# A change to a kernel

A Trainium2 kernel in raw Bass. Each change is traced through the code before it is run; then its result is given, and at the end why.

## The inputs

From the reference program:

~~~python
D_MODEL = 1024
BATCH = 1
SEQ = 1024
DEPTH = 2
GRID_W = 64
CTX_LEN = 256
HEAD_DIM = 64
ROPE_THETA = 10000.0
EPS = 1e-6
Q_BLOCK = 128
NEG_INF = -1e30
ATTN_SCALE = HEAD_DIM ** -0.5
A_HEADS = 8
A_KV_HEADS = 2
B_HEADS = 8
B_KV_HEADS = 2
B_WINDOW = 128
C_WIDTH = 512
C_CONV = 31
D_HEADS = 8
NA_KH = 8
NA_KW = 16
A_Q = A_HEADS * HEAD_DIM
A_KV = A_KV_HEADS * HEAD_DIM
B_Q = B_HEADS * HEAD_DIM
B_KV = B_KV_HEADS * HEAD_DIM
D_W = D_HEADS * HEAD_DIM
EVEN_WIDTHS = (A_Q, A_KV, A_KV, A_Q, B_Q, B_KV, B_KV, B_Q)
ODD_WIDTHS = (C_WIDTH, C_WIDTH, C_WIDTH, D_W, D_W, D_W, D_W)
EVEN_IN = sum(EVEN_WIDTHS)
ODD_IN = sum(ODD_WIDTHS)
EVEN_MIX = A_Q + B_Q
ODD_MIX = C_WIDTH + D_W
DEPTH_2 = 1
CHUNK = 64
N_MIXERS = 4
GLA_HEADS = 4
GLA_DK = (D_MODEL // 2) // GLA_HEADS
GLA_DV = D_MODEL // GLA_HEADS
GLA_GATE_RANK = 16
GLA_TAU = 16.0
GLA_IN = 2 * GLA_HEADS * GLA_DK + 2 * GLA_HEADS * GLA_DV + GLA_GATE_RANK
POOL_WINDOWS = (2, 4, 8, 16)
POOL_GROUPS = len(POOL_WINDOWS)
def setup_inputs(seed=0):
    out = dict(first_inputs(seed))
    for name, value in second_inputs(seed + 1).items():
        if name != "x":
            out[name + "_2"] = value
    return out
def setup_inputs(seed=0):
    import zlib
    import numpy as np
    out = dict(_drawn_inputs(seed))
    spreads = {}
    factors = {'mod_b': 3.976,
     'norm_g': 5.072,
     'a_q_gain': 8.0,
     'a_k_gain': 8.0,
     'b_sink': 8.0,
     'c_dw_b': 8.0,
     'c_ln_g': 7.54,
     'c_ln_b': 8.0,
     'd_rpb': 8.0,
     'ffn_norm_w_2': 4.266,
     'final_norm_w_2': 2.838,
     'gla_norm_w_2': 4.95,
     'ffn_conv_b_2': 4.321}
    for name, (base, spread) in spreads.items():
        noise = np.random.default_rng([zlib.crc32(name.encode()), seed]).standard_normal(out[name].shape)
        drawn = base * np.exp(spread * noise) if base else spread * noise
        out[name] = __import__('jax').numpy.asarray(drawn.astype(out[name].dtype))
    for name, factor in factors.items():
        out[name] = (out[name] * factor).astype(out[name].dtype)
    return out
~~~

## The kernel

This version passes the check below. Parts that the changes do not touch are left out, as marked.

~~~python
from contextlib import ExitStack
import concourse.bass as bass
from concourse import mybir
from concourse.alu_op_type import AluOpType as ALU
ACT = mybir.ActivationFunctionType
F32 = mybir.dt.float32
AX_X = mybir.AxisListType.X
P = 128
LAT, CTX, D = 1024, 256, 1024
TOK = LAT + CTX
KT = D // P
BANK = 512
SLOT = 3 * BANK
# ... lines 14 to 17 left out
GH, GDV, CHUNK, NCH = 4, 256, 64, LAT // 64
# ... lines 19 to 74 left out
def group_plan(sizes):
    items = [(g, j) for g, n in enumerate(sizes) for j in range(n)]
    first = [sum(sizes[:g]) for g in range(len(sizes) + 1)]
    steps = [dict() for _ in range(len(items) + 24)]
    at = -1
    for n, (g, j) in enumerate(items):
        steps[n]["F"] = n
        at = max(at + 1, first[g + 1] + 3)
        steps[at]["B"] = n
        steps[at + 2]["PV"] = n
        if j == 0:
            steps[first[g + 1]]["M0"] = g
            steps[first[g + 1] + 1]["M1"] = g
            steps[first[g + 1] + 1]["R0"] = g
            steps[first[g + 1] + 2]["R1"] = g
            steps[at]["NB"] = g
        if j == sizes[g] - 1:
            steps[at + 3]["OE"] = g
            steps[at + 5]["DEN"] = g
            steps[at + 7]["RC"] = g
            steps[at + 7]["MIX"] = g
            steps[at + 8]["OM"] = g
    while not steps[-1]:
        steps.pop()
    return items, first, steps
def program(nc, wall, wdown, wglr, wgate2, vec, xl_in, xc_in, consts, ropes, bmask, dmask, rpb, out):
    with ExitStack() as ctx:
# ... lines 102 to 116 left out
        DEC = sb("chunk_decay", [P, GH, NCH])
# ... lines 118 to 122 left out
        ps = ctx.enter_context(nc.psum_tensor("ps", [P, 8 * BANK], F32))
# ... lines 124 to 153 left out
        GKT = area(16384, 4, LAT)
# ... lines 155 to 159 left out
        STATE = area(40960, 2, GDV)
# ... lines 161 to 165 left out
        R_PS, KV_PS, O_PS, SSQ_PS = 0, 2 * BANK, 4 * BANK, 6 * BANK
        BLK, NBLK = 4, GH * NCH // 4
# ... lines 168 to 176 left out
        S1, S24, S3 = [v.rearrange("p (k m) -> p k m", k=4) for v in (XC[:, 1024:1536], XC[:, 1536:2048], area(40960, BANK))]
# ... lines 178 to 189 left out
        UP_FIRST = [0, 6 * BANK]
# ... lines 191 to 231 left out
        g_ready = sem("act_tiles_ready")
# ... lines 233 to 251 left out
        kv_ready = sem("chunk_kv_ready")
        st_ready = sem("state_ready")
# ... lines 254 to 317 left out
        S_T, NM_BC, PV_O, MISC = 0, 4 * BANK, 6 * BANK, 7 * BANK
# ... lines 319 to 357 left out
        D_TB = [4 * BANK, 5 * BANK]
# ... lines 359 to 374 left out
        TB, OB = 6 * BANK, 7 * BANK
        MROW = area(14336, MOD0 * P)[0:2, :]
        def mod_rows(m, n=1):
            q, r = divmod(m, 4)
            b = (TB if q == 3 else tile("mod0", "mod")[1] + q * BANK) + r * P
# ... lines 380 to 577 left out
        def _(pe):
# ... lines 579 to 690 left out
            def grid_attention(t_next):
                for s in range(2):
                    pe.wait_ge(ps_free[s], (t_next + 1 - s) // 2)
                def scores(u):
# ... lines 695 to 698 left out
                    for c, n in D_CHUNKS:
                        k0 = LAT if c == D_LOCAL else b0 + c
                        for a in range(2):
                            r = slice(64 * a, 64 * a + 64)
                            o = S_T + 2 * a * BANK + c
# ... lines 704 to 758 left out
            def soft_attention(at, t_next):
# ... lines 760 to 773 left out
                def fill(n):
# ... lines 775 to 779 left out
                    for half in range(2):
                        r = slice(64 * half, 64 * half + 64)
                        o = S_T + (2 * (n % 2) + half) * BANK
                        mm = pe.matmul(ps[:, o:o + BANK], QK[r, 4, kt * P:(kt + 1) * P], QK[r, 0:4, c0:c1],
# ... lines 784 to 786 left out
                for st, ahead in zip(at["plan"], at["plan"][1:] + [{}]):
# ... lines 788 to 801 left out
                    if "PV" in st:
# ... lines 803 to 809 left out
                        for kv in range(2):
                            for half in range(2):
                                r = slice(64 * half, 64 * half + 64)
                                o = PV_O + 256 * kv
                                heads = p[:, kv * BANK:(kv + 1) * BANK].rearrange("p (x a q) -> p x a q", x=2, a=2)[:, :, half, :]
                                mm = pe.matmul(ps[r, o:o + 256], VE[:, kt, 64 * kv:64 * kv + 64], heads,
                                               start=(j == 0 and kv == 0), stop=(j == len(groups[g]["keys"]) - 1),
# ... lines 817 to 861 left out
                    mm = pe.matmul(ps[:, o:o + 512], H[:, k, i * P:(i + 1) * P], W[:, :, k, :],
                                   start=(k == 0), stop=(k == KT - 1))
                mm.then_inc(ps_ready, 1)
            def layer_norm_sums():
                t, o = tile("od", "lnm")
                wait_slot(t)
                for j in range(4):
                    pe.wait_ge(conv_done, j + 1)
                    for c, n in lat:
                        mm = pe.matmul(ps[:, o + c:o + c + n], ONES, U[:, j, PAD + c:PAD + c + n], start=(j == 0), stop=(j == 3))
                mm.then_inc(ps_ready, 1)
            def layer_norm_squares():
                t, o = tile("od", "lnv")
                wait_slot(t)
                for j in range(4):
                    pe.wait_ge(sq_ready, SQ_BASE["ln"] + j + 1)
                    for c, n in lat:
                        mm = pe.matmul(ps[:, o + c:o + c + n], ONES, XC[:, c:c + n], start=(j == 0), stop=(j == 3))
                    if j < 3:
                        mm.then_inc(sq_used, 1)
                mm.then_inc(ps_ready, 1)
            for x, kind in enumerate(("cg", "dq", "dk", "dg")):
                for j in range(4):
                    if (kind, j) == ("dk", 0):
                        layer_norm_sums()
                    if (kind, j) == ("dk", 2):
                        layer_norm_squares()
                    product(("od", kind, j), g0 + 12 + 4 * x + j, hrow, full if kind == "dk" else lat)
            pe.wait_ge(g_ready, G_BASE["od_end"])
            grid_attention(TINDEX[("odO", "res", 0)])
            pe.wait_ge(d_mixed, QT)
            pe.wait_ge(mix_ready, 4)
            for m in range(KT):
                product(("odO", "res", m), GBASE["odO"] + m,
                        lambda k, c, n: CG[:, k, c:c + n] if k < 4 else DG[:, k - 4, c:c + n], lat)
            norm_sums("n2")
            def hg(k, c, n):
                return HG[:, k, c:c + n]
            g0 = GBASE["gla"]
            for m in range(4):
                product(("gla", "k", m), g0 + m, hg, lat, (lambda k: (h_ready, 16 + k + 1)) if m == 0 else None)
            pe.wait_ge(small_in, 32)
            t, o = tile("gla", "glr")
            wait_slot(t)
            for k in range(KT):
                for c, n in lat:
                    mm = pe.matmul(ps[0:16, o + c:o + c + n], GSMALL_Wv[:, k, :], HG[:, k, c:c + n], start=(k == 0), stop=(k == KT - 1))
            mm.then_inc(ps_ready, 1)
            pe.wait_ge(glr_ready, 1)
            for m in range(4):
                t, o = tile("gla", "z", m)
                wait_slot(t)
                for c, n in lat:
                    mm = pe.matmul(ps[:, o + c:o + c + n], GSMALL_2[:, m * P:(m + 1) * P], GLR[0:16, c:c + n], start=True, stop=True)
                mm.then_inc(ps_ready, 1)
                if m % 2 == 0:
                    for i in range(4):
                        wait_weight(g0 + 4 + 2 * m + i)
                for n in range(4 * m, 4 * m + 4):
                    i = n % QT
                    t, o = tile("gla", "v", n)
                    wait_slot(t)
                    for k in range(KT):
                        mm = pe.matmul(ps[:, o:o + 512], HG[:, k, i * P:(i + 1) * P], W[:, :, k, :],
                                       start=(k == 0), stop=(k == KT - 1))
                    mm.then_inc(ps_ready, 1)
            for h in range(GH):
                product(("gla", "q", h), g0 + 12 + h, hg, lat)
                pe.wait_ge(kd_ready, h + 1)
                if h:
                    pe.wait_ge(kt_free, h)
                for i in range(QT):
                    mm = pe.transpose(ps[:, TB + i * P:TB + (i + 1) * P], GKT[:, h, i * P:(i + 1) * P], IDENT)
                mm.then_inc(kt_ready, 1)
            tn = TINDEX[("glaO", "res", 0)]
            for s in range(2):
                pe.wait_ge(ps_free[s], (tn + 1 - s) // 2)
            pe.wait_ge(kt_free, GH)
            pe.wait_ge(g_ready, G_BASE["gla_end"])
            steps = GH * NCH
# ... lines 942 to 950 stand in the diff
                blk = i // BLK
                pe.wait_ge(st_ready, i + 1)
                if i % BLK == 0 and blk >= 2:
                    pe.wait_ge(oe_ready, blk - 1)
                for half in range(2):
                    col = O_PS + (blk % 2) * BANK + half * 256 + (c % BLK) * CHUNK
                    mm = pe.matmul(ps[:, col:col + CHUNK], STATE[:, i % 2, half * P:(half + 1) * P],
                                   GQT[:, h, c * CHUNK:(c + 1) * CHUNK], start=True, stop=True)
                mm.then_inc(o_ready, 1)
            def r_product(i):
                m, k = divmod(i, KT)
                if k == 0:
                    wait_weight(g0 + 16 + m)
                    if m:
                        pe.wait_ge(r_free, m)
                for c, n in lat:
                    mm = pe.matmul(ps[:, R_PS + c:R_PS + c + n], W[:, (g0 + 16 + m) % WSLOTS, k, :], HG[:, k, c:c + n],
                                   start=(k == 0), stop=(k == KT - 1))
                if k == KT - 1:
                    mm.then_inc(r_ready, 1)
            def head_sums(h):
                if h:
                    pe.wait_ge(gn_ms, h)
                pe.wait_ge(gn_sum, h + 1)
                for c, n in lat:
# ... lines 976 to 984 stand in the diff
                    head_sums(i // NCH - 1)
            pe.wait_ge(r_free, 8)
            pe.wait_ge(oe_ready, NBLK - 1)
            g1 = GBASE["glaO"]
            def gla_out(m, k):
                t, o = tile("glaO", "res", m)
                for c, n in lat:
                    mm = pe.matmul(ps[:, o + c:o + c + n], W[:, (g1 + m) % WSLOTS, k, :], GR[:, k, c:c + n],
                                   start=(k == 0), stop=(k == KT - 1))
                if k == KT - 1:
                    mm.then_inc(ps_ready, 1)
            wait_weight(g1)
            for k in range(6):
                pe.wait_ge(gm_ready, k + 1)
                gla_out(0, k)
            pe.wait_ge(oe_ready, NBLK)
            head_sums(3)
            wait_weight(g1 + 1)
            for k in range(6):
                gla_out(1, k)
            for m in range(2):
                for k in range(6, KT):
                    pe.wait_ge(gm_ready, k + 1)
                    gla_out(m, k)
            for m in range(2, KT):
                product(("glaO", "res", m), g1 + m, lambda k, c, n: GR[:, k, c:c + n], lat)
            norm_sums("n4")
            g0 = GBASE["up"]
            pe.wait_ge(ps_free[0], TINDEX[("glaO", "res", KT - 1)] // 2 + 1)
            for m in range(2):
                wait_weight(g0 + m)
                for k in range(KT):
                    if m == 0:
                        pe.wait_ge(h_ready, 24 + k + 1)
                    for c, n in lat:
                        o = UP_FIRST[m] + c
                        mm = pe.matmul(ps[:, o:o + n], W[:, ring_of(g0 + m) % WSLOTS, k, :], HG[:, k, c:c + n],
                                       start=(k == 0), stop=(k == KT - 1))
                mm.then_inc(up_ready, 1)
            def block_product(bank, weights, tokens, start):
                for k in range(4):
                    mm = pe.matmul(ps[:, bank * BANK:(bank + 1) * BANK], weights[:, k, :], tokens[:, k, :],
                                   start=(start and k == 0), stop=(k == 3), skip_group_check=True)
                return mm
            h11, h21, h22 = HG[:, 0:4, 0:512], HG[:, 4:8, 0:512], HG[:, 4:8, 512:1024]
            def last_part(j):
                pe.wait_ge(c2_read, 2 * j + 1)
                pe.wait_ge(w_sums, 4 * j + 4)
                block_product(up_banks(j)[2], S24, h22, False).then_inc(u_c12, 1)
            for j in range(UP_T // 2 - 1):
                g = g0 + 2 * (j + 1)
                for x in range(2):
                    wait_weight(g + x)
                a1, a2 = [W[:, ring_of(g + x) % WSLOTS] for x in range(2)]
                b = up_banks(j)
                if j == 0:
                    pe.wait_ge(ps_free[1], TINDEX[("n4", "nrm", 0)] // 2 + 1)
                elif j == 1:
                    pe.wait_ge(fc_ready, 2)
                else:
                    pe.wait_ge(c11_read, j - 1)
                block_product(b[1], a1[:, 4:8, :], h21, True)
                if j:
                    last_part(j - 1)
                if j >= 2:
                    pe.wait_ge(c2_read, 2 * (j - 2) + 2)
                block_product(b[0], a1[:, 0:4, :], h11, True).then_inc(u_c11, 1)
                if j == 0:
                    pe.wait_ge(fc_ready, 2)
                    pe.wait_ge(h_sums, 4)
                block_product(b[3], a2[:, 4:8, :], T4, True)
                pe.wait_ge(u_copied, 3 * j + 1)
                pe.wait_ge(w_sums, 4 * j + 3)
                block_product(b[0], S24, T2, False).then_inc(u_u2, 1)
                if j >= 2:
                    pe.wait_ge(c12_read, j - 1)
                block_product(b[2], S1, T1, True)
                pe.wait_ge(u_copied, 3 * j + 2)
                block_product(b[0], S3, T3, False).then_inc(u_u3, 1)
            last_part(UP_T // 2 - 2)
            for m in range(KT):
                t, o = tile("down", "res", m)
                wd = WD_FIRST if m == 0 else WD[m % 2]
# ... lines 1068 to 1081 left out
        def _(act):
# ... lines 1083 to 1147 left out
            def grid_attention():
# ... lines 1149 to 1155 left out
                def copy(u, c):
# ... lines 1157 to 1161 left out
                    act.activation(DPT[:, u % 2, c * BANK:c * BANK + n], ps[:, D_TB[tg % 2]:D_TB[tg % 2] + n], ACT.Copy)\
# ... lines 1163 to 1172 left out
            def soft_attention(at):
                ring, items = at["ring"], at["items"]
                for st in at["plan"]:
                    if "F" in st:
# ... lines 1177 to 1184 left out
                        o = S_T + 2 * (n % 2) * BANK
                        act.activation(ring[n % len(ring)], ps[:, o:o + 2 * BANK], ACT.Copy).then_inc(at["filled"], 1)
# ... lines 1187 to 1245 left out
            for m in range(4):
                evac(("gla", "k", m), GKT[:, m, :], LAT)
# ... lines 1248 to 1265 left out
            for h in range(GH):
                evac(("gla", "q", h), GQT[:, h, :], LAT, ACT.Copy, 128 ** -0.5)
                act.wait_ge(kt_ready, h + 1)
                act.activation(GKT[:, h, :], ps[:, TB:TB + LAT], ACT.Copy).then_inc(kt_free, 1)
# ... lines 1270 to 1278 left out
            for blk in range(NBLK):
                h, q = divmod(blk, 4)
                act.wait_ge(o_ready, BLK * (blk + 1))
                act.activation(gla_o(h)[:, :, q * 256:(q + 1) * 256],
                               ps[:, O_PS + (blk % 2) * BANK:O_PS + (blk % 2 + 1) * BANK].rearrange("p (a s) -> p a s", a=2), ACT.Copy)\
# ... lines 1284 to 1308 left out
            for j in range(UP_T // 2 - 1):
                i = j + 1
                b0 = up_banks(j)[0] * BANK
# ... lines 1312 to 1314 left out
                act.activation(C_FIRST[j % 2][:, 0:512], ps[:, b0:b0 + BANK], ACT.Copy).then_inc(u_copied, 1)
                gate_silu(2 * i - 2, 2 * i if j else 1)
                act.wait_ge(u_u2, j + 1)
                act.activation(C_FIRST[j % 2][:, 512:1024], ps[:, b0:b0 + BANK], ACT.Copy).then_inc(u_copied, 1)
# ... lines 1319 to 1321 left out
                act.activation(C_SECOND[:, 0:512], ps[:, b0:b0 + BANK], ACT.Copy).then_inc(u_copied, 1)
# ... lines 1323 to 1330 left out
        def _(dve):
# ... lines 1332 to 1503 left out
            def grid_attention():
                dve.wait_ge(x_saved, 16 * (KT // 2))
                def copy(u, c):
# ... lines 1507 to 1511 left out
                    dve.tensor_copy(DPT[:, u % 2, c * BANK:c * BANK + n], ps[:, D_TB[tg % 2]:D_TB[tg % 2] + n])\
                       .then_inc(d_t_free[tg % 2], 1)
                def bias_and_maximum(u, a):
                    g, h = u // 4, 2 * (u % 4) + a
                    o = S_T + 2 * a * BANK
# ... lines 1517 to 1532 left out
                for s in range(PAIRS + 5):
                    if s >= 7 and s % 4 == 3:
                        g = s // 4 - 1
                        dve.wait_ge(d_pv, 4 * g + 4)
                        dve.tensor_tensor(gated(g), ps[:, PV_O:PV_O + BANK].rearrange("p (m q) -> p m q", m=4), gated(g), ALU.mult)\
# ... lines 1538 to 1540 left out
                        dve.tensor_tensor(gated(g), ps[:, MISC:MISC + BANK].rearrange("p (m q) -> p m q", m=4), gated(g), ALU.mult)\
# ... lines 1542 to 1555 left out
            def soft_attention(at):
# ... lines 1557 to 1566 left out
                def maximum(n):
# ... lines 1568 to 1570 left out
                    o = S_T + 2 * (n % 2) * BANK
# ... lines 1572 to 1581 left out
                    dve.tensor_tensor(top, ps[:, o:o + 2 * BANK], one, ALU.max).then_inc(at["maxed"], 1)
                for st in at["plan"]:
                    if "OE" in st:
# ... lines 1585 to 1587 left out
                        dve.tensor_tensor(gv, ps[:, PV_O:PV_O + BANK].rearrange("p (m q) -> p m q", m=4), gv, ALU.mult)\
# ... lines 1589 to 1600 left out
                    for half in range(2):
# ... lines 1602 to 1606 left out
                        dve.tensor_reduce(nm[:, 4 * half:4 * half + 4],
                                          ps[:, MISC:MISC + BANK].rearrange("p (h k) -> p h k", h=4), AX_X, ALU.max,
# ... lines 1609 to 1616 left out
                    if "OM" in st:
# ... lines 1618 to 1621 left out
                        dve.tensor_tensor(gv, ps[:, MISC:MISC + BANK].rearrange("p (m q) -> p m q", m=4), gv, ALU.mult)\
                           .then_inc(at["mixed"], 1)
                    if "F" in st and at["is_masked"][st["F"]]:
                        n = st["F"]
                        g, j = items[n]
                        o = S_T + 2 * (n % 2) * BANK
                        s = ps[:, o:o + 2 * BANK].rearrange("p (h q) -> p h q", h=HEADS)
# ... lines 1629 to 1671 left out
            dve.wait_ge(late_mod_read, 4)
            residual("evO", 0, "n1")
            dve.wait_ge(late_mod_read, 4 + KT)
            finish_mod(1, 24, MODRAW[:, :, :])
            norm("n1")
            dve.wait_ge(u_zero, 2)
            for j in range(4):
                t, o = ready("od", "cv", j)
                dve.wait_ge(sig_ready, j + 1)
                dve.tensor_tensor(U[:, j, PAD:PAD + LAT], ps[:, o:o + LAT], SG, ALU.mult).then_inc(ps_free[t % 2], 1)
                dve.wait_ge(ps_free[t % 2], t // 2 + 1)
                dve.engine_nop().then_inc(u_done, 1)
            for j in range(4):
                acc = XC[:, (j % 2) * LAT:(j % 2 + 1) * LAT]
                if j >= 2:
                    dve.wait_ge(conv_done, j - 1)
                w = VOFF["conv_w"] + CONV * j
                link(dve.tensor_scalar(acc, U[:, j, 0:LAT], V[:, w:w + 1], vcol("conv_b", j), ALU.mult, ALU.add))
                for k in range(1, CONV):
                    link(dve.scalar_tensor_tensor(acc, U[:, j, k:k + LAT], V[:, w + k:w + k + 1], acc, ALU.mult, ALU.add))
                dve.tensor_copy(U[:, j, PAD:PAD + LAT], acc).then_inc(conv_done, 1)
            t, o = ready("od", "lnm")
            for j in range(4):
                dve.scalar_tensor_tensor(U[:, j, PAD:PAD + LAT], ps[:, o:o + LAT], -1.0 / 512, U[:, j, PAD:PAD + LAT],
                                         ALU.mult, ALU.add).then_inc(ln_sub, 1)
            dve.wait_ge(ln_sub, 4)
            dve.engine_nop().then_inc(ps_free[t % 2], 1)
            t, o = ready("od", "lnv")
            mean_square("ln", 0, o, t, XC[:, LAT:2 * LAT], LAT, 512)
            for j in range(4):
                dve.tensor_tensor(U[:, j, PAD:PAD + LAT], U[:, j, PAD:PAD + LAT], XC[:, LAT:2 * LAT], ALU.mult).then_inc(ln_mul, 1)
            for j in range(4):
                dve.wait_ge(ln_act, j + 1)
                dve.wait_ge(g_ready, G_BASE["cg"] + j + 1)
                dve.tensor_tensor(CG[:, j, :], CG[:, j, :], U[:, j, PAD:PAD + LAT], ALU.mult).then_inc(mix_ready, 1)
            dve.wait_ge(mix_ready, 4)
            dve.wait_ge(g_ready, G_BASE["od_end"])
            link(dve.memset(ZERO, 0.0))
            grid_attention()
            residual("odO", 1, "n2")
            two_norms()
            dve.wait_ge(pool_done, 2)
            for m in range(4):
                t, o = ready("gla", "z", m)
                if m:
                    dve.wait_ge(kd_ready, m)
                link(dve.tensor_scalar(S01[:, 0, :], ps[:, o:o + LAT], vcol("gate_b", m), None, ALU.add))
                dve.engine_nop().then_inc(ps_free[t % 2], 1)
                dve.engine_nop().then_inc(zb_ready, 1)
                dve.wait_ge(sp_ready, m + 1)
                link(dve.scalar_tensor_tensor(S01[:, 1, :], S01[:, 0, :], 0.0, S01[:, 1, :], ALU.min, ALU.subtract))
                link(dve.tensor_tensor_scan(S01[:, 0, :], SMASK, S01[:, 1, :], 0.0, ALU.mult, ALU.add))
                gs = S01[:, 0, :].rearrange("p (c s) -> p c s", s=CHUNK)
                dve.tensor_tensor(S01[:, 1, :].rearrange("p (c s) -> p c s", s=CHUNK),
                                  gs[:, :, CHUNK - 1:CHUNK].to_broadcast([P, NCH, CHUNK]), gs, ALU.subtract).then_inc(gc_ready, 1)
                dve.wait_ge(ge_ready, m + 1)
                dve.wait_ge(g_ready, G_BASE["od_end"] + m + 1)
                dve.tensor_tensor(GKT[:, m, :], GKT[:, m, :], S01[:, 1, :], ALU.mult).then_inc(kd_ready, 1)
            def head_add(h):
                dve.wait_ge(gn_sq, 2 * h + 2)
                dve.tensor_tensor(S01[:, 0, :], S01[:, 0, :], SQ_B, ALU.add).then_inc(gn_sum, 1)
            def head_mean(h):
                dve.wait_ge(gn_ps, h + 1)
                if h:
                    dve.wait_ge(gm_ready, 2 * h)
                dve.tensor_scalar(S01[:, 1, :], ps[:, SSQ_PS:SSQ_PS + LAT], 1.0 / GDV, EPS, ALU.mult, ALU.add).then_inc(gn_ms, 1)
            def head_reciprocal(h, quarter):
                dve.wait_ge(gn_sd, h + 1)
                rs = S01[:, 1, quarter * 256:(quarter + 1) * 256]
                dve.reciprocal(rs, rs).then_inc(gn_rs, 1)
            def head_mix(h, j):
                dve.wait_ge(gn_rs, 4 * h + 4)
                x = gla_o(h)[:, j, :]
                link(dve.scalar_tensor_tensor(x, x, vcol("gla_g", 2 * h + j), S01[:, 1, :], ALU.mult, ALU.mult))
                dve.wait_ge(r_free, 2 * h + j + 1)
                dve.tensor_tensor(GR[:, 2 * h + j, :], GR[:, 2 * h + j, :], x, ALU.mult).then_inc(gm_ready, 1)
            for i in range(GH * NCH):
                h, c = divmod(i, NCH)
                dve.wait_ge(kv_ready, i + 1)
                if i >= 2:
# ... lines 1752 to 1758 stand in the diff
                    dve.scalar_tensor_tensor(STATE[:, i % 2, :], STATE[:, (i - 1) % 2, :], DEC[:, h, c:c + 1], kv,
                                             ALU.mult, ALU.add).then_inc(st_ready, 1)
                if h and c == 7:
                    head_add(h - 1)
                if h and c == 10:
                    head_mean(h - 1)
                if h and c >= 12:
                    head_reciprocal(h - 1, c - 12)
                if h > 1 and c in (1, 3):
                    head_mix(h - 2, c // 2)
            for j in range(2):
                head_mix(2, j)
            head_add(3)
            head_mean(3)
            for quarter in range(4):
                head_reciprocal(3, quarter)
            for j in range(2):
                head_mix(3, j)
            residual("glaO", None, "n4")
            norm("n4", "ffn_g", lambda k: HG[:, k, :])
            dve.wait_ge(x_saved, 16 * KT)
            h11, h12, h21, h22 = HG[:, 0:4, 0:512], HG[:, 0:4, 512:1024], HG[:, 4:8, 0:512], HG[:, 4:8, 512:1024]
            dve.tensor_tensor(T1, h12, h11, ALU.subtract).then_inc(h_sums, 1)
            dve.wait_ge(h_sums, 1)
            dve.tensor_tensor(T2, h22, T1, ALU.subtract).then_inc(h_sums, 1)
            dve.wait_ge(h_sums, 2)
            dve.tensor_tensor(T4, T2, h21, ALU.subtract).then_inc(h_sums, 1)
            dve.tensor_tensor(T3, h22, h12, ALU.subtract).then_inc(h_sums, 1)
            def conv(m, src, done):
                i = up_ffn(m)
                dve.wait_ge(fa_ready, done)
                link(dve.scalar_tensor_tensor(FACC[:, m % 4, 1:LAT], src[:, 0:LAT - 1], vcol("ffn_w", 3 * i + 1),
                                              FACC[:, m % 4, 1:LAT], ALU.mult, ALU.add))
                dve.scalar_tensor_tensor(FACC[:, m % 4, 2:LAT], src[:, 0:LAT - 2], vcol("ffn_w", 3 * i),
                                         FACC[:, m % 4, 2:LAT], ALU.mult, ALU.add).then_inc(fc_ready, 1)
                dve.wait_ge(fc_ready, done)
            def gate_product(i):
                dve.wait_ge(fs_ready, i + 1)
                dve.tensor_tensor(ACTV[:, i, :], FACC[:, 2 * i % 4, :], FACC[:, (2 * i + 1) % 4, :], ALU.mult).then_inc(fm_ready, 1)
            for m in range(2):
                conv(m, ps[:, UP_FIRST[m]:UP_FIRST[m] + LAT], m + 1)
            for j in range(UP_T // 2 - 1):
                i = j + 1
                b0, b1, b2, b3 = [ps[:, x * BANK:(x + 1) * BANK] for x in up_banks(j)]
                dve.wait_ge(u_copied, 3 * j + 1)
                c = C_FIRST[j % 2]
                dve.tensor_tensor(c[:, 0:512], b1, c[:, 0:512], ALU.add).then_inc(c11_read, 1)
                gate_product(i - 1)
                dve.wait_ge(u_copied, 3 * j + 3)
                dve.tensor_tensor(C_SECOND[:, 512:1024], b2, C_SECOND[:, 0:512], ALU.add).then_inc(c2_read, 1)
                dve.wait_ge(c2_read, 2 * j + 1)
                dve.tensor_tensor(C_SECOND[:, 0:512], C_SECOND[:, 0:512], b3, ALU.subtract).then_inc(c2_read, 1)
                conv(2 * i + 1, C_SECOND, 2 * i + 1)
                dve.wait_ge(u_c12, j + 1)
                dve.wait_ge(u_copied, 3 * j + 2)
                dve.tensor_tensor(c[:, 512:1024], b2, c[:, 512:1024], ALU.add).then_inc(c12_read, 1)
                conv(2 * i, c, 2 * i + 2)
            gate_product(UP_T // 2 - 1)
            residual("down", None, "n5")
            norm("n5", "out_g", lambda k: XL[:, k, :])
def kernel(**inputs):
    import numpy as np
    import concourse.bacc as bacc
    from concourse.bass_utils import run_bass_kernel_spmd as run
    x = {k: np.asarray(v) for k, v in inputs.items()}
    def tiles(w):
        k, m = w.shape
        return w.reshape(k // P, P, m // P, P).transpose(2, 1, 0, 3).reshape(m // P, P, k)
    def cols(v):
        return v.reshape(-1, P).T
    even = x["ev_w_in"][0]
    parts = {}
    at = 0
    for name, width in (("aq", 512), ("ak", 128), ("av", 128), ("ag", 512), ("bq", 512), ("bk", 128), ("bv", 128), ("bg", 512)):
        parts[name] = even[:, at:at + width]
        at += width
    order = np.concatenate([np.arange(h * DH, (h + 1) * DH) for t in range(4) for h in (t, t + 4)])
    ev = {s: np.concatenate([parts[s + "q"][:, order], parts[s + "k"], parts[s + "v"], parts[s + "g"]], axis=1) for s in "ab"}
    od = tiles(x["od_w_in"][0])
    cv, cgl, cg, dq, dk, dv, dg = (od[4 * i:4 * i + 4] for i in range(7))
    gla = tiles(x["gla_w_in_2"][0][:, :3072])
    up = tiles(x["ffn_w_up_2"][0])
    mod0, evb = tiles(x["mod_w"][0]), tiles(ev["b"])
    wall = np.concatenate([
        mod0[:MOD0], tiles(ev["a"]), evb[:6],
        np.concatenate([evb[6:, None], mod0[MOD0:].reshape(4, 2, P, D)], axis=1).reshape(-1, P, D),
        np.concatenate([tiles(x["ev_w_out"][0])[:, None], tiles(x["mod_w"][1]).reshape(KT, 3, P, D)], axis=1).reshape(-1, P, D),
        np.stack([t for pair in zip(cgl, cv) for t in pair]), dv, cg, dq, dk, dg, tiles(x["od_w_out"][0]),
        gla[4:8], gla[8:16], gla[0:4], gla[16:24], tiles(x["gla_w_out_2"][0]),
        np.stack([t for pair in zip(up[:DOWN_K], up[DOWN_K:]) for t in pair])])
    wdown = tiles(x["ffn_w_down_2"][0])
    wglr = x["gla_w_in_2"][0][:, 3072:].reshape(KT, P, 16).transpose(1, 0, 2).reshape(P, KT * 16)
    vec = np.concatenate([
# ... lines 1852 to 1898 left out
~~~

## The check

Each version is built for the chip and then run in the instruction-level simulator with its race detector on. The run must end, and the outputs must be finite and agree with the reference within bounds. A version can fail by a data race, a semaphore race, a deadlock, NaN or inf, wrong values, a read of memory that it has not written, or a refusal by the build. The simulator fills memory that was never written with NaN and refuses most reads of bytes that still belong to an earlier tile.

## Change 1, to the kernel above

~~~diff
--- before.py
+++ after.py
@@ -942,9 +942,10 @@
             def kv(i):
                 h, c = divmod(i, NCH)
                 r = 64 * (c % 2)
-                if i >= 2:
-                    pe.wait_ge(st_ready, i - 1)
-                pe.matmul(ps[:, KV_PS + (i % 2) * BANK:KV_PS + (i % 2) * BANK + GDV], GKT[r:r + 64, h, (c // 2) * P:(c // 2 + 1) * P],
+                if i >= 4:
+                    pe.wait_ge(st_ready, i - i % 2 - 2)
+                o = KV_PS + (i // 2 % 2) * BANK + (i % 2) * GDV
+                pe.matmul(ps[:, o:o + GDV], GKT[r:r + 64, h, (c // 2) * P:(c // 2 + 1) * P],
                           GV[r:r + 64, c // 2, h * GDV:(h + 1) * GDV], start=True, stop=True).then_inc(kv_ready, 1)
             def chunk_out(i):
                 h, c = divmod(i, NCH)
@@ -976,9 +977,11 @@
                     mm = pe.matmul(ps[:, SSQ_PS + c:SSQ_PS + c + n], ONES, S01[:, 0, c:c + n], start=True, stop=True)
                 mm.then_inc(gn_ps, 1)
             kv(0)
+            kv(1)
             for i in range(steps):
-                if i + 1 < steps:
-                    kv(i + 1)
+                if i % 2 == 0 and i + 2 < steps:
+                    kv(i + 2)
+                    kv(i + 3)
                 r_product(i)
                 chunk_out(i)
                 if i % NCH == 8 and i >= NCH:
@@ -1752,7 +1755,8 @@
                     dve.wait_ge(o_ready, i - 1)
                 if i:
                     dve.wait_ge(st_ready, i)
-                kv = ps[:, KV_PS + (i % 2) * BANK:KV_PS + (i % 2) * BANK + GDV]
+                kv_at = KV_PS + (i // 2 % 2) * BANK + (i % 2) * GDV
+                kv = ps[:, kv_at:kv_at + GDV]
                 if c == 0:
                     dve.tensor_copy(STATE[:, i % 2, :], kv).then_inc(st_ready, 1)
                 else:
~~~

### Trace

1. The hunks in order.
- Hunk 1, PE `kv(i)`: the wait becomes `st_ready >= i - i % 2 - 2` for `i >= 4`. The output moves to `KV_PS + (i // 2 % 2) * BANK + (i % 2) * GDV`, in PSUM banks 2 and 3. The operand rows `r = 64 * (c % 2)` are unchanged.
- Hunk 2, PE main loop: `kv(0)` and `kv(1)` are issued up front, then `kv(i + 2)` and `kv(i + 3)` on even `i`. It touches `kv_ready` and `st_ready`.
- Hunk 3, DVE: the read address `kv_at` follows the same formula.

2. Addresses. `KV_PS = 2 * BANK` = 1024 and `GDV` = 256.
- i=0: columns 1024..1279, bank 2 low half, rows 0..63.
- i=1: 1280..1535, bank 2 high half, rows 64..127.
- i=2: 1536..1791, bank 3 low.
- i=3: 1792..2047, bank 3 high.
- i=4: 1024 again.
- i=63: 31 % 2 = 1, so 1024 + 512 + 256 = 1792..2047.

All of these stay below `O_PS` = 2048 and above the `R_PS` range 0..1023. Each output is 256 fp32 inside one bank on all 128 partitions, since lhsT is `[64, 128]`. The DVE formula is the same, so writer and reader agree on columns.

3. Counts. `kv_ready` gets 2 increments up front and 2 for each even `i` from 0 to 60 (i=62: 64 < 64 is false). That gives 2 + 62 = 64 = `steps`. The kv calls are issued in ascending order. The Trainium skill, PSUM — Partial Sum Buffer, states that matmuls start and complete in program order. So `kv_ready >= i + 1` means `kv(i)` is complete, and no semaphore ambiguity arises.

4. Can the loops deadlock?
- At loop i=0, `kv(2)` and `kv(3)` have no wait. `chunk_out(0)` needs `st_ready >= 1`, and DVE step 0 needs only `kv_ready >= 1`.
- At loop i=2, `kv(4)` waits `st_ready >= 2`, which `chunk_out(1)` already waited for. `kv(5)` waits 5 - 1 - 2 = 2.
- At loop i=30, `kv(32)` and `kv(33)` wait 30, met by `chunk_out(29)`.
- At loop i=60, `kv(62)` and `kv(63)` wait 60, met by `chunk_out(59)`.
- DVE step i waits `o_ready >= i - 1`, which comes from `chunk_out(i - 2)`, and that needs only `st_ready >= i - 1`.

No cycle forms. The positions of `head_sums` and `head_add` are unchanged.

5. Is a slot overwritten before DVE has read it? `kv(4)` and `kv(5)` reuse bank 2, which DVE steps 0 and 1 read. `st_ready >= 2` covers both, because each step's increment rides on the reading instruction. `kv(6)` and `kv(7)` reuse bank 3 and wait 4, covering steps 2 and 3. `kv(62)` and `kv(63)` wait 60, covering steps 58 and 59, the last readers of bank 3 (58 // 2 = 29, odd). The write-after-read side is closed by `pe.wait_ge(st_ready, i - i % 2 - 2)`. First use of banks 2 and 3 follows the unchanged `ps_free`, `kt_free` and `g_ready` waits ahead of the loop.

6. Does `start=True` on `kv(1)` spoil `kv(0)` in the same bank? The same PSUM page says a first matmul clears the written-bits of the whole bank on the quadrants it writes but leaves the data, which VectorE can still read. Both matmuls are `start=True, stop=True` and nothing accumulates, so the values of `kv(0)` survive for DVE step 0.

7. Can DVE read a bank while PE is still writing its other half? This pairing did not exist before, since chunk i used bank `i % 2` alone.
- DVE step 0 waits `dve.wait_ge(kv_ready, i + 1)` = 1. It has no `o_ready` wait (`i >= 2` false) and no `st_ready` wait (`if i` false).
- It then runs `dve.tensor_copy(STATE[:, 0, :], kv)` from columns 1024..1279 of bank 2.
- `kv(1)` writes columns 1280..1535 of bank 2 on all four quadrants. It is issued straight after `kv(0)` with no wait, and it raises `kv_ready` to 2.
- DVE step 0 does not wait for 2, and `kv(1)` does not wait for `st_ready >= 1`.
- The DVE lines before step 0 (the `kd_ready` products) precede PE's transposes, so they carry nothing about `kv(1)`.

No semaphore orders the PE write of `kv(1)` against the DVE read of step 0. The PSUM page says two engines on one bank and quadrant collide even at disjoint columns, and that guarding must go by bank and quadrant rather than by address. This is an unordered pair in bank 2.

8. Does the same gap recur for later pairs?
- DVE step 2 reads bank 3 low after `kv_ready >= 3` and `o_ready >= 1`. `o_ready` reaches 1 from `chunk_out(0)`, which PE issues after `kv(3)`. Matmuls complete in order, so `kv(3)` is done by then.
- In general step i (even, at least 2) waits for `chunk_out(i - 2)`, issued after `kv(i + 1)` in loop trip i - 2.
- Step 30 waits `o_ready >= 29`, from `chunk_out(28)`, which follows `kv(31)`.
- Step 62 waits 61, from `chunk_out(60)`, which follows `kv(63)`.
- Odd steps read after their own kv, the later of the pair. The next writer of that bank waits for them by step 5.

The gap is confined to the first pair, where `if i >= 2` skips the `o_ready` wait.

9. Do the two matmuls of a pair conflict with each other? `kv(2k)` uses rows 0..63 and `kv(2k + 1)` uses rows 64..127, since `c % 2` follows `i % 2` with `NCH` = 16. The Trainium skill, TensorE: Matmul & The Clock Gate, says the row tile follows the operands' start partition and that matmuls in distinct row groups run concurrently. The PSUM page adds that different row tiles may not access one bank at the same time, and software has to synchronise them.
- `kv(0)` and `kv(1)` are now adjacent on PE and both write bank 2, all quadrants, 256 columns each.
- The wait inside `kv(5)` is `st_ready >= 2`, the same value as for `kv(4)`. It is already satisfied and says nothing about completion of `kv(4)`.
- No kv waits on `kv_ready`.

Before the change, even chunks went to bank 2 and odd chunks to bank 3, so the row tiles never shared a bank. Now all 32 pairs do, which makes a second bank conflict, met first at `kv(0)` and `kv(1)`.

10. Operand legality. The lhsT and rhs slices are untouched. The output starts at partition 0, fp32, aligned. The DVE instruction keeps one PSUM input. No SBUF or PSUM space is added. The Trainium skill does not say whether the builder itself rejects two row tiles in one bank, so no refusal follows from the printed lines.

11. Weighing. Addresses, counts and slot reuse are consistent, and there is no hang. Two bank conflicts remain, both lacking an ordering on every schedule. The first met is the pair of row-tile writes `kv(0)` and `kv(1)` into bank 2 with no wait between them, repeated for every pair. Right behind is DVE step 0 reading bank 2 on `kv_ready >= 1` while `kv(1)` writes it. A pass would need the detector to track bytes only, but the check counts PSUM bank conflicts as races. The forecast is a data race in bank 2 at the start of the chunk loop.

Verdict before the run: it fails with a data race (chance of passing: 8 in 100).

### Result

The version failed with a data race.

~~~text
PsumBankConflict: PSUM bank conflict (core 0): PE WRITE(ps) and the earlier PE WRITE(ps) both use PSUM bank 2, partitions 0-31, and nothing orders them: the earlier instruction is PE instruction #4589 and engine PE is only synchronized with PE instructions through #4588. PSUM collision: two Tensor Engine matmuls from different row tiles (stationary operands at SBUF partitions 0 and 64, tiling mode 64x128) write the same PSUM bank quadrant (partitions 0-127 and 0-127) without ordering. The PE array runs different row tiles of one tiling mode concurrently; on trn2 this is NRT error 1004 (PSUM_COLLISION) at 4 or more fp32 columns per matmul and silently wrong sums at 1-2 columns.
Prior Instruction I-6956 :  PE Matmult wait:S[act_tiles_ready]>=50 out=[dt.float32@ps_set+1024:[[4096, 128], [1, 256]]] in=[dt.float32@arena_set+20480:[[41728, 64], [1, 256]], dt.float32@arena_set+16384:[[41728, 64], [1, 128]]] start_tensor_calc=True stop_tensor_calc=True tile_size=(64, 128) tile_position=(0, 0)  update:S[chunk_kv_ready]++1
Current Instruction I-6957 :  PE Matmult out=[dt.float32@ps_set+1280:[[4096, 128], [1, 256]]] in=[dt.float32@arena_set+2691072:[[41728, 64], [1, 256]], dt.float32@arena_set+2686976:[[41728, 64], [1, 128]]] start_tensor_calc=True stop_tensor_calc=True tile_size=(64, 128) tile_position=(64, 0)  update:S[chunk_kv_ready]++1
~~~

## Trying a fix

Step 9 found this fault: I-6956 is `kv(0)` at column 1024, row position 0, and I-6957 is `kv(1)` at 1280, row position 64. Each odd product needs its partner's completion. The first DVE read, step 7, needs the same care: both of the pair's increments.

~~~diff
--- before.py
+++ after.py
@@ -945,4 +945,6 @@
                 if i >= 4:
                     pe.wait_ge(st_ready, i - i % 2 - 2)
+                if i % 2:
+                    pe.wait_ge(kv_ready, i)
                 o = KV_PS + (i // 2 % 2) * BANK + (i % 2) * GDV
                 pe.matmul(ps[:, o:o + GDV], GKT[r:r + 64, h, (c // 2) * P:(c // 2 + 1) * P],
@@ -1751,5 +1753,5 @@
             for i in range(GH * NCH):
                 h, c = divmod(i, NCH)
-                dve.wait_ge(kv_ready, i + 1)
+                dve.wait_ge(kv_ready, i - i % 2 + 2)
                 if i >= 2:
                     dve.wait_ge(o_ready, i - 1)
~~~

Waiting for `i` increments on odd `i` puts the first row tile's write before the second. DVE then waits for 2, 2, 4, 4, up to 64, so neither half is read during its partner's write. The total stays 64, and neither product of a pair waits for the pair's own DVE steps, so no cycle forms. Bank reuse stays behind `st_ready`. The remaining risk is an ordering in left-out lines. Chance of passing: 91 in 100.

The patched version passed the check.

The pass confirms that the two waits leave no conflict for the detector; the patched version was not run on a chip. It is a cure: the paired issue and the new bank layout stay, and what goes is the overlap of a pair's two row tiles. The DVE hunk was not tested alone. By step 8 it is needed only for step 0, and later even steps already had that order through `o_ready`. No printed place is left to mend.

## Why change 1 failed

The rule that decides is in the message and on the PSUM page that step 9 cites: software has to order different row tiles of one tiling mode that write one bank quadrant, and queue order is not enough. At 256 columns per matmul a chip would by that rule report error 1004 (not run). Before the change `(i % 2) * BANK` protected the products, with no wait between them, by sending rows 0..63 to bank 2 and rows 64..127 to bank 3.

The trace in hindsight. The forecast was right. Step 9 decided it, and step 11 ranked the pair `kv(0)`, `kv(1)` first, as the message reports. The "now" in step 9's "are now adjacent on PE" should not be read as new for `kv(0)` and `kv(1)`. They were adjacent before the change too: `kv(0)`, then `kv(i + 1)` at i=0, with `if i >= 2` skipping the wait. Only the shared bank is new.

Step 4's "needs only `st_ready >= i - 1`" is false for every fourth chunk from `chunk_out(8)` on, which also runs `pe.wait_ge(oe_ready, blk - 1)`; the change leaves that wait as it was. The result settles step 10's doubt: the build accepted the kernel.

Step 7's conflict follows from the code, but no run showed it: the simulator stopped earlier, and the patched version already orders it. Step 5's first-use claim rested on left-out lines for `tile` and `ps_free`, and step 2's `R_PS` range on the left-out `lat`.

To carry over. When a change packs two matmul outputs into one PSUM bank, compare the start partitions of their operands. If they fall in different row tiles of one tiling mode and write the same quadrants, they need separate banks, or a completion wait or an explicit drain between them, even at disjoint columns.
